# A change to a kernel

A Trainium2 kernel in raw Bass. Each change is traced through the code before it is run; then its result is given, and at the end why.

## The inputs

From the reference program:

~~~python
D_MODEL = 2048
BATCH = 1
SEQ = 256
DEPTH = 1
N_MIXERS = 2
N_META = 16
CONV_WIDTH = 31
HEAD_DIM = 64
N_HEADS = D_MODEL // HEAD_DIM
N_KV_HEADS = N_HEADS // 8
GROUP = N_HEADS // N_KV_HEADS
WINDOW = 128
BLOCK = 128
N_BUCKETS = 32
MAX_DISTANCE = 128
D_FF = ((8 * D_MODEL + 3 * 256 - 1) // (3 * 256)) * 256
QKV_WIDTH = (N_HEADS + 2 * N_KV_HEADS) * HEAD_DIM
RMS_EPS = 1e-6
LN_EPS = 1e-5
NEG_INF = -1e30
CHUNK = 64
CONV_WIDTH_2 = 1024
CONV_K = 3
SGU_WIDTH = 1024
SGU_HEADS = 8
SGU_HEAD_DIM = SGU_WIDTH // SGU_HEADS
SGU_BLOCK = 128
N_BRANCH = 2
IN_COLS = 3 * CONV_WIDTH_2 + 2 * SGU_WIDTH + N_BRANCH * D_MODEL
N_GROUPS = 4
EXPERTS_PER_GROUP = 4
N_EXPERTS = N_GROUPS * EXPERTS_PER_GROUP
TOP_K_INNER = 2
D_EXPERT = D_MODEL // 4
EPS = 1e-6
_drawn_inputs = setup_inputs
def setup_inputs(seed=0):
    out = dict(first_inputs(seed))
    for name, value in second_inputs(seed + 1).items():
        if name != "x":
            out[name + "_2"] = value
    return out
def setup_inputs(seed=0):
    import zlib
    import numpy as np
    out = dict(_drawn_inputs(seed))
    spreads = {}
    factors = {'norm_ffn_post': 3.191,
     'norm_mix_g_2': 3.529,
     'sgu_ln_g_2': 8.0,
     'sgu_ln_b_2': 29.941,
     'sgu_b_s_2': 6.987,
     'norm_ffn_g_2': 4.716,
     'b_router_group_2': 4.571,
     'b_router_expert_2': 64.0,
     'norm_final_g_2': 7.892}
    for name, (base, spread) in spreads.items():
        noise = np.random.default_rng([zlib.crc32(name.encode()), seed]).standard_normal(out[name].shape)
        drawn = base * np.exp(spread * noise) if base else spread * noise
        out[name] = jnp.asarray(drawn.astype(out[name].dtype))
    for name, factor in factors.items():
        out[name] = (out[name] * factor).astype(out[name].dtype)
    return out
~~~

## The kernel

This version passes the check below. Parts that the changes do not touch are left out, as marked.

~~~python
from contextlib import ExitStack, contextmanager
import concourse.bass as bass
from concourse import mybir
ALU = mybir.AluOpType
ACT = mybir.ActivationFunctionType
AX_X = mybir.AxisListType.X
F32 = mybir.dt.float32
F32R = mybir.dt.float32r
BF16 = mybir.dt.bfloat16
I32 = mybir.dt.int32
P = 128
PANEL = 2048
RING = 4
BANK = 512
ds = bass.ds
class Tally:
    def __init__(self, sem):
        self.sem, self.base, self.k = sem, 0, 0
    def mark(self, instruction):
        instruction.then_inc(self.sem, 1)
        self.k += 1
    def wait(self, eng, back=0):
        eng.wait_ge(self.sem, self.base + (self.k - back))
@contextmanager
def rounds(eng, count, *counted):
    before = [t.k for t, _ in counted]
    assert all(isinstance(t.base, int) and t.base == 0 for t, _ in counted)
    with eng.Fori(0, count) as i:
        for t, per in counted:
            t.base = i * per
        yield i
    for (t, per), k in zip(counted, before):
        assert t.k == k + per, (t.k - k, per)
        t.base, t.k = 0, k + per * count
# ... lines 35 to 41 left out
):
    D = x.shape[2]
    T = x.shape[1]
    META = meta_tokens.shape[0]
    TM = META + T
    KT = D // P
    TOK = T // P
    NC = D // BANK
    FF = ffn_w_down.shape[1]
    FT = FF // P
    TAPS = conv_w_dw.shape[1]
    PAD = TAPS - 1 - META
    EXT = PAD + TM
    CW = conv_w_2.shape[2]
    CT = CW // P
    SW = sgu_ln_g_2.shape[1]
    HEADS = sgu_w_s_2.shape[1]
    SBLK = sgu_w_s_2.shape[2]
    HALF = SBLK // 2
    GROUPS = w_router_group_2.shape[2]
    EXPERTS = w_exp_gate_2.shape[1]
    PER = EXPERTS // GROUPS
    DE = w_exp_gate_2.shape[3]
    ET = DE // P
    RMS_EPS, LN_EPS, EPS = 1e-6, 1e-5, 1e-6
    GELU_A = 1.5957691216057308
    GELU_B = GELU_A * 0.044715
    assert T == 2 * P and D == PANEL and SW == HEADS * P and SBLK == P and PAD >= 0 and CW == SW
    A = 0
    B = A + 2 * KT
    C = B + KT
    DN = C + 2 * FT
    ZV = DN + FT
    CH = ZV + 8
    BG = CH + 2 * CT
    U = BG + CT
    GT = U + CT
    UP = GT + 2 * KT
    G = UP + 2 * CT
    MOE = G + KT
    JOB = 3 * PER * ET
    S_B, S_D, S_G = 0, KT, KT + FT
    PE_TAPS, PE_TAPS_LAST = 6, TAPS - 1
    F_C, F_E = 0, 2 * FT
    F_UP = F_E + (UP - CH)
    F_END = F_UP + 4 * CT
    ctx = ExitStack()
    with ctx:
        arena_at = -(-nc.sbuf_base // 32) * 32
        def sb(name, shape, dt=F32):
            return ctx.enter_context(nc.sbuf_tensor(name, shape, dt))
        def sem(name):
            return ctx.enter_context(nc.semaphore(name))
        BIG = FT * T
        big = sb("big", [P, BIG])
        MR = 2 * KT * P + 2 * D + 2 * P + 2 * P + 2 * 2 * ET * P
        moe_r = nc.alloc_sbuf_tensor_at("moe_r", [P, MR], F32R, offset=arena_at)
        moe_f = nc.alloc_sbuf_tensor_at("moe_f", [P, BIG - MR], F32, offset=arena_at + 4 * MR)
        raw = sb("raw", [P, RING, PANEL])
        whi = sb("whi", [P, 2, PANEL], F32R)
        wlo = sb("wlo", [P, 2, PANEL], F32R)
        xT = sb("xT", [P, KT * 2 * TM], F32R)
        h = sb("h", [P, TOK, D])
        tmp = sb("tmp", [P, TOK, D])
        gB = sb("gB", [P, D])
        act = sb("act", [P, 2, 2, T], F32R)
        vT = sb("vT", [P, 6, P])
        ident = sb("ident", [P, P])
        ones = sb("ones", [P, P])
        wsT = sb("wsT", [P, HEADS, P])
# ... lines 112 to 118 left out
        ps = ctx.enter_context(nc.psum_tensor("ps", [P, 8, BANK], F32))
# ... lines 120 to 123 left out
        uext = big[:, 0:KT * EXT].rearrange("p (k c) -> p k c", k=KT)
# ... lines 125 to 130 left out
        UT = 2 * KT
# ... lines 132 to 155 left out
        V_DW = P
        V_CW2 = 5 * P
        vcol = vT[:, :, :].rearrange("p r c -> p (r c)")
        diag = tmp[:, :, :].rearrange("p t (k c) -> p (t k) c", c=P)
        SSQ, SS, RT, RS, MV, BN, SLOTW = 0, 8, 12, 16, 20, 24, 48
        EPS_AT, LN_EPS_AT, WARM = 88, 89, 90
        OHG = TOK * (GROUPS + EXPERTS) + 2 + 2 * 4 * TOK
        GATE = OHG + 4 * 4 * TOK
# ... lines 164 to 192 left out
        diag_ready = sem("diag_ready")
        pe_taps = sem("pe_taps")
        conv_done = sem("conv_done")
# ... lines 196 to 268 left out
            def panel(n, s, src, rows, first=False):
                slot = s % RING
                if not first:
                    if isinstance(n, int) and n + s - RING < B:
                        sp.wait_ge(lo_pool, n + s - RING + 1)
                    else:
                        sp.wait_ge(lo_ready, n + (s - RING - B + 1))
                dst = raw[:, slot, :].rearrange("p (k c) -> p k c", c=rows)
                sp.dma_start(dst, src).then_inc(raw_in[slot], 16)
            def columns(w, c, width=P):
                return w[:, ds(c, width)].rearrange("(k p) n -> p k n", p=P)
            def rows_of(w, r):
                return w[ds(r, P), :].rearrange("(a p) n -> p a n", p=P)
# ... lines 282 to 344 left out
            def expert_in(w, n, s0, e):
                for q in range(4):
                    src = w[ds(e * D + q * (ET * P), ET * P), :].rearrange("(k p) f -> p k f", p=P)
                    panel(n, s0 + q, src, DE)
            def expert_down(n, s0, e):
                for r in range(ET):
                    panel(n, s0 + r, w_exp_d[ds(e * DE + r * P, P), :].rearrange("(a p) n -> p a n", p=P), D)
            def job(n, e0):
                expert_in(w_exp_g, n, 0, e0)
                expert_in(w_exp_u, n, 4, e0)
                with sp.Fori(0, PER - 1) as e:
                    expert_in(w_exp_g, n + e * 12, 8, e0 + e + 1)
                    expert_in(w_exp_u, n + e * 12, 12, e0 + e + 1)
                    expert_down(n + e * 12, 16, e0 + e)
                expert_down(n, JOB - 4, e0 + (PER - 1))
# ... lines 360 to 371 left out
        def _(pool):
# ... lines 373 to 375 left out
            pool.memset(zrow[:, :], 0.0).then_inc(ones_ready, 1)
            own.wait(pool)
            pool.affine_select(out=ident[:, :], in_=ident[:, :], compare_op=ALU.not_equal, fill=1.0, base=0,
                               pattern=[[-1, P]], channel_multiplier=1).then_inc(ident_ready, 1)
            pool.wait_ge(ssq_ready, 3)
            pool.memset(uext[:, :, 0:PAD], 0.0).then_inc(pad_ready, 1)
            with pool.Fori(0, KT // 2) as r:
                n = r * 4
# ... lines 384 to 400 left out
            for t in range(TOK):
                pool.wait_ge(v_norm, t + 1)
                own.mark(pool.tensor_tensor(vbuf[:, t, :], vbuf[:, t, :], gB[:, 0:SW], ALU.mult))
                own.wait(pool)
                pool.tensor_tensor(vbuf[:, t, :], vbuf[:, t, :], gB[:, SW:2 * SW], ALU.add).then_inc(v_ready, 1)
            pool.wait_ge(v_ready, 2)
            pool.dma_start(gB[:, :], norm_ffn_g_2.to_broadcast([P, D])).then_inc(gain_in, 16)
# ... lines 408 to 415 left out
            own.mark(pool.memset(wsT[:, 0, :], 1.0))
            own.wait(pool)
            pool.affine_select(out=wsT[:, 0, :], in_=wsT[:, 0, :], compare_op=ALU.is_gt, fill=0.0, base=0,
                               pattern=[[1, P]], channel_multiplier=-1).then_inc(tri_ready, 1)
# ... lines 420 to 423 left out
        def _(a):
            own = Tally(act_own)
            fn = nc.scalar.activation
            def hi(n, s, s_slot=None):
                if not (isinstance(n, int) and n + s < 2):
                    a.wait_ge(mm_done, n + (s - 1))
                a.wait_ge(raw_in[s % RING], n * 4 + (16 * (s // RING) + 16))
                fn(whi[:, s % 2, :], raw[:, s % RING, :], ACT.Copy).then_inc(hi_ready, 1)
            def root(src, dst, scale, eps):
                fn(dst, src, ACT.Sqrt, bias=eps, scale=scale).then_inc(root_ready, 1)
            def warm(q):
                fn(st[:, WARM + q:WARM + q + 1], st[:, EPS_AT:EPS_AT + 1], ACT.Sqrt)
            def squares(src, t, rows_in=P):
                fn(tiles[0:rows_in, 8 * t:8 * t + 8, :].rearrange("p k c -> p (k c)"), src, ACT.Square,
                   accum_out=st[0:rows_in, SS + t:SS + t + 1]).then_inc(ssq_ready, 1)
# ... lines 439 to 445 left out
            a.wait_ge(x_in[1], 16)
            squares(h[:, 1, :], 1)
            a.wait_ge(ssq_ready, 3)
            root(st[:, SS:SS + 3], st[:, RT:RT + 3], 1.0 / D, st[:, EPS_AT:EPS_AT + 1])
            a.wait_ge(scale_ready, 1)
            fn(tmp[:, 0, :], h[:, 0, :], ACT.Copy, scale=st[:, RS:RS + 1]).then_inc(xn_ready, 1)
            hi(0, 0)
            a.dma_start(wst, sgu_w_s_2[0].rearrange("h i j -> i h j")).then_inc(ws_in, 16)
            a.dma_start(wr[:, :, 0:GROUPS], w_router_group_2[0].rearrange("(k p) g -> p k g", p=P)).then_inc(wr_in, 16)
            a.dma_start(wr[:, :, GROUPS:GROUPS + EXPERTS],
                        w_router_expert_2[0].rearrange("(k p) g -> p k g", p=P)).then_inc(wr_in, 16)
            a.wait_ge(vec_ready, 1)
            for k in range(KT):
                a.wait_ge(turned, k + 1)
                fn(xTA[:, k, 0:TM], ps[:, k % 4, 0:TM], ACT.Copy,
                   scale=vcol[:, V_PRE + k:V_PRE + k + 1]).then_inc(xhi_ready, 1)
            hi(0, 1)
            def a_group(g):
                for s in range(4):
                    m = s // 2
                    if s % 2:
                        a.wait_ge(glu_done, g * 2 + (m + 2 - 1))
                    hi(g * 4, s + 2)
                    if s % 2:
                        fn(sgA[:, m, :], ps[:, 4 + s, 0:TM], ACT.Sigmoid,
                           bias=vcol[:, ds(g * 2 + (V_BIN + KT + m), 1)]).then_inc(sig_a, 1)
            def diagonals(g, count):
                a.wait_ge(pe_taps, g)
                for tap in range(TAPS - count, TAPS):
                    fn(diag[:, tap, :], ident[:, :], ACT.Copy,
                       scale=vcol[:, ds(g * 2 + (V_DW + tap * KT + 1), 1)]).then_inc(diag_ready, 1)
            with a.Fori(0, KT // 2 - 1) as g:
                a_group(g)
                diagonals(g, PE_TAPS)
            a_group(KT // 2 - 1)
            diagonals(KT // 2 - 1, PE_TAPS_LAST)
            for q in range(4):
                a.wait_ge(cent, q + 1)
                fn(tmp[:, q // 2, (q % 2) * 4 * T:(q % 2 + 1) * 4 * T],
                   cv[:, 4 * q:4 * q + 4, :].rearrange("p k c -> p (k c)"), ACT.Square).then_inc(sq_done, 1)
            a.wait_ge(ws_turned, 1)
            for b in range(2):
                fn(wsT[:, 4 * b:4 * b + 4, :].rearrange("p h i -> p (h i)"), ps[:, 2 + b, :], ACT.Copy).then_inc(ws_ready, 1)
            a.wait_ge(sums_done, 2)
            root(ps[:, 1, 0:T], rstdb, 1.0 / D, st[:, LN_EPS_AT:LN_EPS_AT + 1])
            def silu_tile(j, s):
                a.wait_ge(z_ready, j + (s + 1))
                a.wait_ge(u_ready, j + (s - 1 + 2))
                fn(sg[:, s % 2, :], xs[:, s % 2, :], ACT.Sigmoid).then_inc(zs_ready, 1)
            def split_act(src, step, s, panel, ready=None):
                if ready is not None:
                    a.wait_ge(ready[0], ready[1])
                if panel is not None:
                    a.wait_ge(mm_done, panel - 1)
                fn(act[:, s % 2, 0, :], src, ACT.Copy).then_inc(act_hi, 1)
            def tile_of(v, j, s):
                if isinstance(j, int):
                    return v[:, j + s, :]
                return v[:, ds(j + s, 1), :].rearrange("p a c -> p (a c)")
# ... lines 505 to 510 left out
            def b_group(j, last=False):
                for s in range(4):
                    if not (last and s == 3):
                        hi(j + B, s + 2)
                    if not (last and s >= 2):
                        split_act(xs[:, s % 2, :], S_B, s, None, (u_ready, j + (s + 3 + 2)))
                    if not last:
                        silu_tile(j, s + 4)
# ... lines 519 to 540 left out
            def pre(ssq_at, added, n=None):
                for t in range(TOK):
                    if t and n is not None:
                        hi(n, 1)
                    a.wait_ge(add_done, added - 4 * (TOK - 1 - t))
                    fn(tmp[:, t, :], h[:, t, :], ACT.Square, accum_out=st[:, SS + t:SS + t + 1]).then_inc(ssq_ready, 1)
                    a.wait_ge(ssq_ready, ssq_at + t + 1)
                    root(st[:, SS + t:SS + t + 1], st[:, RT + t:RT + t + 1], 1.0 / D, st[:, EPS_AT:EPS_AT + 1])
            def turn(count, gain, bank):
                for k in range(KT):
                    a.wait_ge(turned, KT * count + k + 1 + (k + 1) % 2)
                    b = bank + k // 2 % 4
                    fn(xT5[:, k, 0:T], ps[:, b, k % 2 * T:k % 2 * T + T], ACT.Copy,
                       scale=vcol[:, gain + k:gain + k + 1]).then_inc(xhi_ready, 1)
            post(0, C)
            turn(1, V_FPRE, 0)
            def half(f, s, bank):
                a.wait_ge(feat_free, f + (s + 4 - 1))
                fn(t1[:, s % 2, :], ps[:, bank, T:2 * T], ACT.Copy).then_inc(feat_half, 1)
            with a.Fori(0, FT // 2) as g:
                for s in range(4):
# ... lines 562 to 569 left out
                def group(j, last=False):
                    for s in range(4):
                        if not (last and s == 3):
                            hi(j + n0, s + 2)
                        if not (last and s >= 2):
                            split_act(tile_of(src, j, s + 2), step, s, None)
# ... lines 576 to 594 left out
            def halves(n0, f0, count):
                with a.Fori(0, (count) // 4) as r:
                    j = r * 4
                    for s in range(4):
                        a.wait_ge(mm_done, j + (n0 + s + 1))
                        half(j + f0, s, 4 + s)
                        hi(j + n0, s + 2)
# ... lines 602 to 625 left out
            for q in range(4):
                src = yc if q < 2 else tiles[:, UT:UT + CT, :]
                k = (q % 2) * 4
                if q == 2:
                    a.wait_ge(ys_ready, CT)
                fn(xT5[:, 4 * q:4 * q + 4, 0:T], src[:, k:k + 4, :], ACT.Copy).then_inc(pair_hi, 1)
            with a.Fori(0, (2 * CT) // 4) as r:
                j = r * 4
# ... lines 634 to 638 left out
            for s in range(2):
                a.wait_ge(fused_done, 1)
                fn(act[:, s, 0, :], tiles[:, s, :], ACT.Copy).then_inc(act_hi, 1)
            def g_group(j, last=False):
                for s in range(4):
                    if not (last and s >= 2):
                        hi(j + G, s + 2)
                        split_act(tile_of(tiles, j, s + 2), S_G, s, None)
# ... lines 647 to 651 left out
            for t in range(TOK):
                a.wait_ge(xn_ready, 7 + t + 1)
                fn(tH[:, t, :], tmp[:, t, :], ACT.Copy).then_inc(thi_ready, 1)
            for q in range(8):
                a.wait_ge(tt_turned, q + 1)
                fn(tiles[:, 2 * q:2 * q + 2, :].rearrange("p k c -> p (k c)"), ps[:, q, :], ACT.Copy).then_inc(tt_ready, 1)
            a.wait_ge(r_shift, 1)
            fn(st[:, 64:72], st[:, 56:64], ACT.Exp).then_inc(r_exp, 1)
# ... lines 660 to 663 left out
            def gathered(count, q):
                a.wait_ge(gath_done, count + (q + 1))
                fn(tok_rows[:, q * BANK:(q + 1) * BANK], ps[:, 0, :], ACT.Copy).then_inc(rows_ready, 1)
            def gathered_hi(count, q):
                a.wait_ge(rows_turned, count + (q + 1))
                fn(xg[:, 0, 4 * q:4 * q + 4, :].rearrange("p k c -> p (k c)"), ps[:, 3 - 2 * (q % 2), :], ACT.Copy).then_inc(xg_hi, 1)
            def turned_hi(count, dst):
                a.wait_ge(hid_turned, count)
                fn(dst[:, 0, :, :].rearrange("p k c -> p (k c)"), ps[:, 2, :], ACT.Copy).then_inc(hT_hi, 1)
            def result_hi():
                for c in range(NC):
                    fn(yh[:, 0, c * BANK:(c + 1) * BANK], ps[:, 4 + c, :], ACT.Copy).then_inc(y_hi, 1)
            def silu_gate():
                fn(gsl, ps[:, 0, :], ACT.Sigmoid).then_inc(sig_g, 1)
# ... lines 678 to 680 left out
            with a.Fori(0, jobs) as jb:
# ... lines 682 to 690 left out
                a.wait_ge(slot_done, jb + 1)
                fn(SelT, ps[:, 3, 0:2 * P].rearrange("p (t c) -> p t c", t=TOK), ACT.Copy).then_inc(selT_ready, 1)
                fn(st[:, SLOTW:SLOTW + PER], ps[:, 3, 2 * P:2 * P + PER], ACT.Copy).then_inc(selT_ready, 1)
                def gate_up(n, s0, turn_at):
                    for q in range(6):
                        hi(n, s0 + q)
                    turned_hi(turn_at, hT)
                    silu_gate()
                    hi(n, s0 + 6)
                    hi(n, s0 + 7)
# ... lines 701 to 725 left out
        def _(v):
            own = Tally(dve_own)
            V = nc.vector
            def lo(n, s):
                v.wait_ge(hi_ready, n + (s + 1))
                V.tensor_tensor(wlo[:, s % 2, :], raw[:, s % RING, :], whi[:, s % 2, :], ALU.subtract).then_inc(lo_ready, 1)
            def flat(x3):
                return x3.rearrange("p k c -> p (k c)")
            def tile_of(t, j, s):
                if isinstance(j, int):
                    return t[:, j + s, :]
                return t[:, ds(j + s, 1), :].rearrange("p a c -> p (a c)")
            V.memset(st[:, 0:EPS_AT], 0.0).then_inc(var_ready, 1)
            V.memset(st[:, EPS_AT:EPS_AT + 1], RMS_EPS).then_inc(var_ready, 1)
            V.memset(st[:, LN_EPS_AT:LN_EPS_AT + 1], LN_EPS).then_inc(var_ready, 1)
            v.wait_ge(vec_turned, 1)
            V.tensor_copy(flat(vT[:, 0:4, :]), ps[:, 0, :])
            V.tensor_copy(vT[:, 4, 0:TAPS * KT - 3 * P], ps[:, 1, 0:TAPS * KT - 3 * P])
            V.tensor_copy(vT[:, 5, 0:3 * CT], ps[:, 1, P:P + 3 * CT]).then_inc(vec_ready, 1)
            v.wait_ge(root_ready, 1)
            V.reciprocal(st[:, RS:RS + 3], st[:, RT:RT + 3]).then_inc(scale_ready, 1)
            v.wait_ge(scale_ready, 1)
            V.tensor_scalar(tmp[:, 1, :], h[:, 1, :], st[:, RS + 1:RS + 2], None, ALU.mult).then_inc(xn_ready, 1)
            V.tensor_scalar(gB[0:META, :], gB[0:META, :], st[0:META, RS + 2:RS + 3], None, ALU.mult).then_inc(xn_ready, 1)
            for k in range(KT):
                v.wait_ge(xhi_ready, k + 1)
                V.scalar_tensor_tensor(out=xTA[:, k, TM:2 * TM], in0=ps[:, k % 4, 0:TM],
                                       scalar=vcol[:, V_PRE + k:V_PRE + k + 1], in1=xTA[:, k, 0:TM],
                                       op0=ALU.mult, op1=ALU.subtract).then_inc(xlo_ready, 1)
            v.sem_inc(glu_done, 2)
            v.wait_ge(pad_ready, 1)
            def conv_pair(g, taken):
                for m in range(2):
                    v.wait_ge(sig_a, g * 2 + (m + 1))
                    V.scalar_tensor_tensor(out=uext[:, ds(g * 2 + m, 1), PAD:EXT].rearrange("p a c -> p (a c)"),
                                           in0=ps[:, 4 + 2 * m, 0:TM], scalar=vcol[:, ds(g * 2 + (V_BIN + m), 1)],
                                           in1=sgA[:, m, :], op0=ALU.add, op1=ALU.mult).then_inc(glu_done, 1)
                dsts = [cv[:, ds(g * 2 + m, 1), :].rearrange("p a c -> p (a c)") for m in range(2)]
                for tap in range(TAPS):
                    for m in range(2 if tap < TAPS - taken else 1):
                        src = uext[:, ds(g * 2 + m, 1), tap:tap + T].rearrange("p a c -> p (a c)")
                        w = vcol[:, ds(g * 2 + (V_DW + tap * KT + m), 1)]
                        if tap == 0:
                            v.wait_ge(glu_done, g * 2 + (m + 1 + 2))
                            ins = V.tensor_scalar(dsts[m], src, w, vcol[:, ds(g * 2 + (V_BDW + m), 1)], ALU.mult, ALU.add)
                        else:
                            own.wait(v, 1 if m or tap <= TAPS - taken else 0)
                            ins = V.scalar_tensor_tensor(out=dsts[m], in0=src, scalar=w, in1=dsts[m], op0=ALU.mult, op1=ALU.add)
                        if tap == TAPS - 1:
                            ins.then_inc(conv_done, 1)
                        else:
                            own.mark(ins)
                own.wait(v)
                v.wait_ge(pe_taps, g + 1)
                V.tensor_tensor(dsts[1], dsts[1], ps[:, 2, 0:T], ALU.add).then_inc(conv_done, 1)
            with rounds(v, KT // 2 - 1, (own, 2 * TAPS - 1 - PE_TAPS)) as g:
                conv_pair(g, PE_TAPS)
            conv_pair(KT // 2 - 1, PE_TAPS_LAST)
            lo(B, 0)
            lo(B, 1)
            v.wait_ge(sums_done, 1)
            own.mark(V.tensor_scalar(meanb, ps[:, 0, 0:T], 1.0 / D, None, ALU.mult))
            own.wait(v)
            for q in range(4):
                V.tensor_tensor(cv[:, 4 * q:4 * q + 4, :], cv[:, 4 * q:4 * q + 4, :],
                                meanb.rearrange("p (a c) -> p a c", a=1).to_broadcast([P, 4, T]), ALU.subtract).then_inc(cent, 1)
            v.wait_ge(root_ready, 2)
            own.mark(V.reciprocal(rstdb, rstdb))
            own.wait(v)
            v.sem_inc(u_ready, 2)
            def norm_tile(j, s):
                t = xs[:, s % 2, :]
                if not (isinstance(j, int) and j + s < 2):
                    v.wait_ge(act_lo, j + (s - 1))
                own.mark(V.tensor_tensor(t, tile_of(cv, j, s), rstdb, ALU.mult))
                own.wait(v)
                gcol = vcol[:, ds(j + (V_LG + s), 1)]
                bcol = vcol[:, ds(j + (V_LB + s), 1)]
                V.tensor_scalar(t, t, gcol, bcol, ALU.mult, ALU.add).then_inc(z_ready, 1)
            def silu_tile(j, s):
                v.wait_ge(zs_ready, j + (s + 1))
                t = xs[:, s % 2, :]
                V.tensor_tensor(t, t, sg[:, s % 2, :], ALU.mult).then_inc(u_ready, 1)
            def split_act(src, s, count):
                v.wait_ge(act_hi, count)
                V.tensor_tensor(act[:, s % 2, 1, :], src, act[:, s % 2, 0, :], ALU.subtract).then_inc(act_lo, 1)
# ... lines 812 to 816 left out
            def b_group(j, last=False):
                for s in range(4):
                    if not (last and s >= 2):
                        split_act(xs[:, s % 2, :], s, j + (S_B + s + 3))
                    if not last:
                        norm_tile(j, s + 4)
                    if not (last and s == 3):
                        lo(j + B, s + 2)
                    if not last:
                        silu_tile(j, s + 4)
# ... lines 827 to 831 left out
            def post(q, gain, n):
                v.wait_ge(gain_in, gain)
                for t in range(TOK):
# ... lines 835 to 843 left out
                    own.mark(V.reciprocal(st[:, RS + t:RS + t + 1], st[:, RT + t:RT + t + 1]))
                    own.wait(v)
                    v.wait_ge(post_done, 8 * q + NC * (t + 1))
                    V.scalar_tensor_tensor(out=h[:, t, :], in0=tmp[:, t, :], scalar=st[:, RS + t:RS + t + 1],
                                           in1=h[:, t, :], op0=ALU.mult, op1=ALU.add).then_inc(add_done, 4)
                pre(3 + 10 * q + 8, 2 + 4 * q + 2)
                lo(n, 1)
            def total(q, t):
                v.wait_ge(ssq_ready, 3 + 10 * q + NC * (t + 1))
                V.reduce_sum(st[:, SS + t:SS + t + 1], st[:, SSQ + NC * t:SSQ + NC * (t + 1)], AX_X).then_inc(var_ready, 1)
            def pre(ssq_at, root_at, gain=None):
                for t in range(TOK):
                    v.wait_ge(ssq_ready, ssq_at + t + 1)
                    v.wait_ge(root_ready, root_at + t + 1)
                    own.mark(V.reciprocal(st[:, RS + t:RS + t + 1], st[:, RT + t:RT + t + 1]))
                    own.wait(v)
                    if gain is None:
                        V.tensor_scalar(tmp[:, t, :], h[:, t, :], st[:, RS + t:RS + t + 1], None, ALU.mult).then_inc(xn_ready, 1)
                    else:
                        v.wait_ge(gain_in, gain)
                        V.scalar_tensor_tensor(out=tmp[:, t, :], in0=h[:, t, :], scalar=st[:, RS + t:RS + t + 1],
                                               in1=gB[:, :], op0=ALU.mult, op1=ALU.mult).then_inc(xn_ready, 1)
            def turn(count, gain, bank):
                for k in range(KT):
                    v.wait_ge(xhi_ready, KT * count + k + 1 + (k + 1) % 2)
                    b = bank + k // 2 % 4
                    V.scalar_tensor_tensor(out=xT5[:, k, T:2 * T], in0=ps[:, b, k % 2 * T:k % 2 * T + T],
                                           scalar=vcol[:, gain + k:gain + k + 1], in1=xT5[:, k, 0:T],
                                           op0=ALU.mult, op1=ALU.subtract).then_inc(xlo_ready, 1)
# ... lines 873 to 876 left out
            def joined(f, s, bank, dst):
                v.wait_ge(feat_half, f + (s + 1))
                V.tensor_tensor(dst, ps[:, bank, 0:T], t1[:, s % 2, :], ALU.add).then_inc(feat_free, 1)
            with rounds(v, FT // 2, (own, 2)) as g:
                for s in range(4):
# ... lines 882 to 885 left out
                    if s % 2:
                        v.wait_ge(sig_c, g * 2 + (s // 2 + 1))
                        own.mark(V.tensor_tensor(sg[:, s // 2, :], sg[:, s // 2, :], xs[:, s // 2, :], ALU.mult))
                        own.wait(v)
                        v.wait_ge(feat_free, g * 4 + (F_C + s + 5))
                        V.tensor_tensor(tile_of(tiles, g * 2, s // 2), sg[:, s // 2, :], xs[:, 2, :], ALU.mult).then_inc(hid_ready, 1)
            def rows(n0, src, step, count):
                def group(j, last=False):
                    for s in range(4):
                        if not (last and s >= 2):
                            split_act(tile_of(src, j, s + 2), s, j + (step + s + 3))
                        if not (last and s == 3):
                            lo(j + n0, s + 2)
# ... lines 899 to 909 left out
            for b in range(4):
                v.wait_ge(vsq, b + 1)
                t = vscr[:, b * BANK:(b + 1) * BANK]
                own.mark(V.tensor_scalar(t, t, GELU_B, GELU_A, ALU.mult, ALU.add))
                own.wait(v)
                V.tensor_tensor(t, t, ps[:, b, :], ALU.mult).then_inc(varg, 1)
            for b in range(4):
# ... lines 917 to 919 left out
            for t in range(TOK):
                v.wait_ge(v_free, 2 * t + 2)
                for c in range(2):
                    own.mark(V.bn_stats(st[:, BN + 12 * t + 6 * c:BN + 12 * t + 6 * c + 6], vbuf[:, t, c * BANK:(c + 1) * BANK]))
                own.wait(v)
                V.bn_aggr(st[:, MV + 2 * t:MV + 2 * t + 2], st[:, BN + 12 * t:BN + 12 * t + 12].rearrange("p (a c) -> p a c", a=2)).then_inc(var_ready, 1)
                v.wait_ge(root_ready, 10 + t + 1)
                own.mark(V.reciprocal(st[:, RS + t:RS + t + 1], st[:, RT + t:RT + t + 1]))
                own.wait(v)
                V.tensor_scalar(vbuf[:, t, :], vbuf[:, t, :], st[:, MV + 2 * t:MV + 2 * t + 1],
                                st[:, RS + t:RS + t + 1], ALU.subtract, ALU.mult).then_inc(v_norm, 1)
            own.mark(V.memset(pext[:, :, 0:2], 0.0))
            own.wait(v)
            with rounds(v, CT // 2, (own, 8)) as g:
                for s in range(4):
# ... lines 935 to 937 left out
                    if s % 2:
                        v.wait_ge(feat_free, g * 4 + (F_E + s + 5))
                        own.mark(V.tensor_tensor(pext[:, m, 2:T + 2], xs[:, m, :], xs[:, 2, :], ALU.mult))
                        own.wait(v)
                        y = tile_of(yc, g * 2, m)
                        def w(tap):
                            return vcol[:, ds(g * 2 + (V_CW2 + tap * CT + m), 1)]
                        own.mark(V.tensor_scalar(y, pext[:, m, 0:T], w(0), None, ALU.mult))
                        for tap in (1, 2):
                            own.wait(v)
                            own.mark(V.scalar_tensor_tensor(out=y, in0=pext[:, m, tap:tap + T], scalar=w(tap), in1=y,
                                                            op0=ALU.mult, op1=ALU.add))
            own.wait(v)
            with rounds(v, CT // 4, (own, 4)) as r:
                for s in range(4):
                    f = F_E + BG - CH
                    own.wait(v, 1)
                    joined(r * 4 + f, s, 4 + s, xs[:, s % 2, :])
                    lo(r * 4 + BG, s + 2)
# ... lines 957 to 961 left out
            for b in range(4):
                V.tensor_tensor(vmb[:, b * BANK:(b + 1) * BANK].rearrange("p (h n i) -> p h n i", h=2, n=TOK),
                                ps[:, b, :].rearrange("p (h n i) -> p h n i", h=2, n=TOK),
                                bsB[:, 2 * b:2 * b + 2, :].rearrange("p h (a i) -> p h a i", a=1).to_broadcast([P, 2, TOK, P]),
                                ALU.add).then_inc(vm_ready, 1)
            v.sem_inc(ut_ready, 2)
            own.wait(v)
            with rounds(v, CT // 4, (own, 4)) as r:
                for s in range(4):
# ... lines 971 to 976 left out
                    own.mark(V.tensor_scalar(t, t, GELU_B, GELU_A, ALU.mult, ALU.add))
                    own.wait(v)
                    V.tensor_tensor(t, t, xs[:, s % 2, :], ALU.mult).then_inc(uarg, 1)
                    v.wait_ge(usig, r * 4 + (s + 1))
# ... lines 981 to 1013 left out
            def g_rows():
                def group(j, last=False):
                    for s in range(4):
                        if not (last and s >= 2):
                            split_act(tile_of(tiles, j, s + 2), s, j + (S_G + s + 3))
                            lo(j + G, s + 2)
                for s in range(2):
                    split_act(tiles[:, s, :], s, S_G + s + 1)
                with v.Fori(0, (KT - 4) // 4) as r:
                    j = r * 4
                    group(j)
                group(KT - 4, last=True)
# ... lines 1026 to 1035 left out
            R = wk[:, 0:512]
            at = [0]
            def cols(n, shape=None):
                r = R[:, at[0]:at[0] + n]
                at[0] += n
                return r
            def step(ins):
                own.mark(ins)
                own.wait(v)
            NL = GROUPS + EXPERTS
# ... lines 1046 to 1067 left out
            def bc(x2, n):
                return x2.rearrange("p (t a) -> p t a", a=1).to_broadcast([P, TOK, n])
# ... lines 1070 to 1073 left out
            def first_max(oh, d):
                step(V.tensor_scalar(eq, d, 0.0, None, ALU.is_equal))
                step(V.tensor_tensor(eq, eq, pri, ALU.mult))
                step(V.reduce_max(mx, eq, AX_X))
                step(V.tensor_tensor(oh, eq, bc(mx, 4), ALU.is_equal))
# ... lines 1079 to 1127 left out
            def select(jb):
                for t in range(TOK):
                    V.tensor_scalar(Sel[:, t, :], iota, slot[:, t, ds(jb, 1)], None, ALU.is_equal).then_inc(sel_ready, 1)
            def gathered_lo(count, q):
                v.wait_ge(xg_hi, count + (q + 1))
                V.tensor_tensor(flat(xg[:, 1, 4 * q:4 * q + 4, :]), ps[:, 3 - 2 * (q % 2), :], flat(xg[:, 0, 4 * q:4 * q + 4, :]),
                                ALU.subtract).then_inc(xg_lo, 1)
            def turned_lo(count, dst):
                v.wait_ge(hT_hi, count)
                V.tensor_tensor(flat(dst[:, 1, :, :]), ps[:, 2, :], flat(dst[:, 0, :, :]), ALU.subtract).then_inc(hT_lo, 1)
            def result_lo(count, chunks=range(NC)):
                for c in chunks:
                    v.wait_ge(y_hi, count + (c + 1))
                    V.tensor_tensor(yh[:, 1, c * BANK:(c + 1) * BANK], ps[:, 4 + c, :], yh[:, 0, c * BANK:(c + 1) * BANK],
                                    ALU.subtract).then_inc(y_lo, 1)
            def take(t, count, chunks=range(NC), bank=4):
                for c in chunks:
                    v.wait_ge(scat_done, count + (NC * t + c + 1))
                    hc = h[:, t, c * BANK:(c + 1) * BANK]
                    V.tensor_tensor(hc, hc, ps[:, bank + c, :], ALU.add).then_inc(add_done, 1)
            def silu_gate(count):
                v.wait_ge(sig_g, count)
                V.tensor_tensor(gsl, gsl, ps[:, 0, :], ALU.mult).then_inc(gsl_ready, 1)
            def hidden(n, last, weight, count):
                v.wait_ge(mm_done, n + last)
                v.wait_ge(gsl_ready, count)
                V.scalar_tensor_tensor(out=hid, in0=ps[:, 1, :], scalar=st[:, ds(weight, 1)],
                                       in1=gsl, op0=ALU.mult, op1=ALU.mult).then_inc(hid_e, 1)
# ... lines 1156 to 1181 left out
                def gate_up(n, s0, count, turn_at):
                    for q in range(6):
                        lo(n, s0 + q)
                    turned_lo(turn_at, hT)
                    silu_gate(count)
                    lo(n, s0 + 6)
                    lo(n, s0 + 7)
# ... lines 1189 to 1209 left out
            for t in range(TOK):
                v.wait_ge(root_ready, 14 + t + 1)
                own.mark(V.reciprocal(st[:, RS + t:RS + t + 1], st[:, RT + t:RT + t + 1]))
                own.wait(v)
                v.wait_ge(gain_in, 112)
                V.scalar_tensor_tensor(out=tmp[:, t, :], in0=h[:, t, :], scalar=st[:, RS + t:RS + t + 1],
                                       in1=gB[:, :], op0=ALU.mult, op1=ALU.mult).then_inc(fin_ready, 1)
        @block.tensor
        def _(pe):
# ... lines 1219 to 1227 left out
            def a_hi_products(k, slot, bank):
                w = whi[:, slot, k * P:(k + 1) * P]
                mm(ps[:, bank, 0:TM], w, xTA[:, k, 0:TM], start=(k == 0), stop=False)
                mm(ps[:, bank, 0:TM], w, xTA[:, k, TM:2 * TM], start=False, stop=False)
# ... lines 1232 to 1244 left out
            def sums(first, count, bank, src):
                for k in range(count):
                    i = mm(ps[:, bank, 0:T], ones[:, :], src(first, k), start=False, stop=True, skip_group_check=True)
                return i
            def open_bank(bank, width=BANK):
                return mm(ps[:, bank, 0:width], zrow[:, 0:P], zrow[:, 0:width], start=True, stop=True)
            def a_group(g, first=False):
                for s in range(4):
                    bank = 4 + s
                    if not first:
                        pe.wait_ge(glu_done, g * 2 + (s // 2 - 2 + 1 + 2))
                    if not (first and s == 0):
                        pe.wait_ge(hi_ready, g * 4 + (s + 1))
                        for k in range(KT):
                            a_hi_products(k, s % 2, bank)
                    pe.wait_ge(lo_pool, g * 4 + (s + 1))
                    for k in range(KT):
                        i = mm(ps[:, bank, 0:TM], wlo[:, s % 2, k * P:(k + 1) * P], xTA[:, k, 0:TM],
                               start=False, stop=(k == KT - 1))
                    i.then_inc(mm_done, 1)
                    if s == 1 and not first:
                        conv_taps(g, -1, PE_TAPS)
                if not first:
                    conv_sums(g, -2)
            def conv_taps(g, back, count):
                pe.wait_ge(glu_done, g * 2 + (2 * back + 2 + 2))
                pe.wait_ge(conv_done, g * 2 + 2 * back)
                for q in range(count):
                    tap = TAPS - count + q
                    pe.wait_ge(diag_ready, g * PE_TAPS + (back * PE_TAPS + q + 1))
                    src = uext[:, ds(g * 2 + (2 * back + 1), 1), tap:tap + T].rearrange("p a c -> p (a c)")
                    i = mm(ps[:, 2, 0:T], diag[:, tap, :], src, start=(q == 0), stop=(q == count - 1))
                i.then_inc(pe_taps, 1)
            def conv_sums(g, at):
                pe.wait_ge(conv_done, g * 2 + (at + 2))
                for m in range(2):
                    src = cv[:, ds(g * 2 + (at + m), 1), :].rearrange("p a c -> p (a c)")
                    i = mm(ps[:, 0, 0:T], ones[:, :], src, start=False, stop=True, skip_group_check=True)
                return i
            a_group(0, first=True)
            open_bank(0, T)
            open_bank(1, T)
            with pe.Fori(1, KT // 2) as g:
                a_group(g)
            conv_taps(KT // 2, -1, PE_TAPS_LAST)
            conv_sums(KT // 2, -2).then_inc(sums_done, 1)
            pe.wait_ge(ws_in, 16)
            for hd in range(HEADS):
                t = tr(ps[:, 2 + hd // 4, (hd % 4) * P:(hd % 4 + 1) * P], wst[:, hd, :], ident[:, :])
            t.then_inc(ws_turned, 1)
            for q in range(4):
                pe.wait_ge(sq_done, q + 1)
                for k in range(4):
                    at = (q % 2) * 4 * T + k * T
                    i = mm(ps[:, 1, 0:T], ones[:, :], tmp[:, q // 2, at:at + T], start=False, stop=True, skip_group_check=True)
            i.then_inc(sums_done, 1)
            pe.wait_ge(gain_in, 16)
            pe.wait_ge(root_ready, 2)
            pe.wait_ge(glu_done, KT + 2)
            for t in range(TOK):
# ... lines 1305 to 1310 left out
                def all_banks(part, w):
                    for t in range(TOK):
                        for c in range(NC):
                            i = mm(ps[:, t * NC + c, :], act[:, s % 2, part, t * P:(t + 1) * P],
                                   w[:, s % 2, c * BANK:(c + 1) * BANK], start=False, stop=True, skip_group_check=True)
                    return i
# ... lines 1317 to 1335 left out
            def row_stage(n0, step, count):
                with pe.Fori(0, (count - 4) // 4) as r:
                    j = r * 4
                    for s in range(4):
                        row_panel(j + n0, s, j + (step + s + 1))
                for s in range(3):
                    row_panel(n0 + count - 4, s, step + count - 4 + s + 1)
                last_row_panel(n0 + count - 4, 3, step + count)
            row_stage(B, S_B, KT)
            def turn(count, bank):
                pe.wait_ge(xn_ready, 3 + 2 * count)
                for q in range(KT // 2):
                    if q >= 4:
                        pe.wait_ge(xlo_ready, KT * count + 2 * (q - 3))
                    for k in range(2):
                        for t in range(TOK):
                            at = (2 * q + k) * P
                            i = tr(ps[:, bank + q % 4, k * T + t * P:k * T + (t + 1) * P], tmp[:, t, at:at + P], ident[:, :])
                    i.then_inc(turned, 2)
# ... lines 1355 to 1370 left out
            def feature_stage(n0, f0, count, fresh=None):
                peeled = 0 if fresh is None else 1
                for s in range(4 * peeled):
                    feature_panel(n0, s, f0 + s + 1, 4 + s, fresh=None if s else fresh).then_inc(mm_done, 1)
                with pe.Fori(peeled, (count) // 4) as r:
                    j = r * 4
                    for s in range(4):
                        feature_panel(j + n0, s, j + (f0 + s + 1), 4 + s).then_inc(mm_done, 1)
# ... lines 1379 to 1388 left out
                def banks(o, w):
                    for t in range(TOK):
                        for c in range(2):
                            for k in range(2):
                                i = mm(ps[:, 2 * t + c, :], xT5[:, 2 * q + k, o * T + t * P:o * T + (t + 1) * P],
                                       w[:, q % 2, k * SW + c * BANK:k * SW + (c + 1) * BANK],
                                       start=False, stop=True, skip_group_check=True)
                    return i
# ... lines 1397 to 1436 left out
            NL = GROUPS + EXPERTS
# ... lines 1438 to 1450 left out
            mm(ps[:, 1, 8:12], ones[:, :], ohg[:, 0:4], start=True, stop=False)
            mm(ps[:, 1, 8:12], ones[:, :], ohg[:, 4:8], start=False, stop=True).then_inc(rank_done, 1)
            pe.wait_ge(jobs_ready, 1)
            pe.wait_ge(tlo_ready, 2)
            jobs = nc.tensor.value_load(sti[0:1, 0:1], min_val=GROUPS, max_val=GROUPS + 1)
            gates = wk[:, GATE:GATE + 8]
            def gather(count, q):
                pe.wait_ge(rows_ready, count + q)
                for t in range(TOK):
                    for src in (tH, tL):
                        i = mm(ps[:, 0, :], Sel[:, t, :], src[:, t, q * BANK:(q + 1) * BANK],
                               start=(t == 0 and src is tH), stop=(t == TOK - 1 and src is tL))
                i.then_inc(gath_done, 1)
            def turn_rows(count, q):
                pe.wait_ge(rows_ready, count + (q + 1))
                if q >= 2:
                    pe.wait_ge(xg_lo, count + q - 1)
                for k in range(4):
                    i = tr(ps[:, 3 - 2 * (q % 2), k * P:(k + 1) * P], tok_rows[:, (4 * q + k) * P:(4 * q + k + 1) * P], ident[:, :])
                i.then_inc(rows_turned, 1)
            def in_panel(n, s, q, bank):
                pe.wait_ge(hi_ready, n + (s + 1))
                for o in range(2):
                    for k in range(4):
                        mm(ps[:, bank, :], xg[:, o, 4 * q + k, :], whi[:, s % 2, k * DE:(k + 1) * DE],
                           start=(q == 0 and o == 0 and k == 0), stop=False)
                pe.wait_ge(lo_ready, n + (s + 1 - B))
                for k in range(4):
                    i = mm(ps[:, bank, :], xg[:, 0, 4 * q + k, :], wlo[:, s % 2, k * DE:(k + 1) * DE],
                           start=False, stop=(q == 3 and k == 3))
                i.then_inc(mm_done, 1)
            def expert_in(n, s0, bank):
                for q in range(4):
                    in_panel(n, s0 + q, q, bank)
            def down_panel(n, s, r, src):
                def banks(o, w):
                    for c in range(NC):
                        i = mm(ps[:, 4 + c, :], src[:, o, r, :], w[:, s % 2, c * BANK:(c + 1) * BANK],
                               start=False, stop=True, skip_group_check=True)
                    return i
                pe.wait_ge(hi_ready, n + (s + 1))
                banks(0, whi)
                banks(1, whi)
                pe.wait_ge(lo_ready, n + (s + 1 - B))
                banks(0, wlo).then_inc(mm_done, 1)
            def turn_hidden(count):
                pe.wait_ge(hid_e, count)
                for k in range(ET):
                    i = tr(ps[:, 2, k * P:(k + 1) * P], hid[:, k * P:(k + 1) * P], ident[:, :])
                i.then_inc(hid_turned, 1)
            def scatter(t, bank, chunks=range(NC)):
                for c in chunks:
                    mm(ps[:, bank + c, :], SelT[:, t, :], yh[:, 0, c * BANK:(c + 1) * BANK], start=True, stop=False)
                    mm(ps[:, bank + c, :], SelT[:, t, :], yh[:, 1, c * BANK:(c + 1) * BANK],
                       start=False, stop=True).then_inc(scat_done, 1)
# ... lines 1506 to 1534 left out
                def gate_up(n, s0, count):
                    pe.wait_ge(gsl_ready, count)
                    expert_in(n, s0, 0)
                    turn_hidden(count)
                    expert_in(n, s0 + 4, 1)
# ... lines 1540 to 1567 left out
_INS = ['x', 'meta_tokens', 'conv_w_in', 'conv_b_in', 'conv_w_dw', 'conv_b_dw', 'conv_ln_g', 'conv_ln_b',
# ... lines 1569 to 1573 left out
def kernel(**inputs):
# ... lines 1575 to 1579 left out
    for name in _INS:
        a = np.ascontiguousarray(inputs[name])
        arrays[f"in_{name}"] = a
        args.append(nc.dram_tensor(f"in_{name}", a.shape, mybir.dt.from_np(a.dtype), kind="ExternalInput").ap())
    o = nc.dram_tensor("out", inputs["x"].shape, F32, kind="ExternalOutput").ap()
# ... lines 1585 to 1588 left out
~~~

## The check

Each version is built for the chip and then run in the instruction-level simulator with its race detector on. The run must end, and the outputs must be finite and agree with the reference within bounds. A version can fail by a data race, a semaphore race, a deadlock, NaN or inf, wrong values, a read of memory that it has not written, or a refusal by the build. The simulator fills memory that was never written with NaN and refuses most reads of bytes that still belong to an earlier tile. The race detector takes semaphore waits and drains, with what follows from them, as order. Queue order serves between TensorE's matmuls and transposes, except in the row-tile case below; on another engine it does not order a compute instruction's write after an earlier compute instruction's read, whatever the distance. It also counts as data races, when nothing orders them, two engines on one PSUM bank and 32-partition quadrant, reads included; two matmuls from different row tiles of one tiling mode into one bank and quadrant; and two Pool instructions in which different Q7 cores both read or both write the same 16 partitions, the cores being counted from each operand's start partition. A wait on an engine's compute instruction covers its earlier compute instructions. Most reads of SBUF or PSUM bytes last written under another tensor's name are refused, padding included.

## Change 1, to the kernel above

~~~diff
--- before.py
+++ after.py
@@ -81,7 +81,7 @@
     MOE = G + KT
     JOB = 3 * PER * ET
     S_B, S_D, S_G = 0, KT, KT + FT
-    PE_TAPS, PE_TAPS_LAST = 6, TAPS - 1
+    PE_TAPS, PE_TAPS_LAST = 2, TAPS // 2
     F_C, F_E = 0, 2 * FT
     F_UP = F_E + (UP - CH)
     F_END = F_UP + 4 * CT
@@ -470,10 +470,12 @@
                         fn(sgA[:, m, :], ps[:, 4 + s, 0:TM], ACT.Sigmoid,
                            bias=vcol[:, ds(g * 2 + (V_BIN + KT + m), 1)]).then_inc(sig_a, 1)
             def diagonals(g, count):
-                a.wait_ge(pe_taps, g)
-                for tap in range(TAPS - count, TAPS):
-                    fn(diag[:, tap, :], ident[:, :], ACT.Copy,
-                       scale=vcol[:, ds(g * 2 + (V_DW + tap * KT + 1), 1)]).then_inc(diag_ready, 1)
+                a.wait_ge(pe_taps, g * 2)
+                for m in range(2):
+                    for q in range(count):
+                        tap = TAPS - count + q
+                        fn(diag[:, m * KT + q, :], ident[:, :], ACT.Copy,
+                           scale=vcol[:, ds(g * 2 + (V_DW + tap * KT + m), 1)]).then_inc(diag_ready, 1)
             with a.Fori(0, KT // 2 - 1) as g:
                 a_group(g)
                 diagonals(g, PE_TAPS)
@@ -761,24 +763,22 @@
                                            in0=ps[:, 4 + 2 * m, 0:TM], scalar=vcol[:, ds(g * 2 + (V_BIN + m), 1)],
                                            in1=sgA[:, m, :], op0=ALU.add, op1=ALU.mult).then_inc(glu_done, 1)
                 dsts = [cv[:, ds(g * 2 + m, 1), :].rearrange("p a c -> p (a c)") for m in range(2)]
-                for tap in range(TAPS):
-                    for m in range(2 if tap < TAPS - taken else 1):
+                for tap in range(TAPS - taken):
+                    for m in range(2):
                         src = uext[:, ds(g * 2 + m, 1), tap:tap + T].rearrange("p a c -> p (a c)")
                         w = vcol[:, ds(g * 2 + (V_DW + tap * KT + m), 1)]
                         if tap == 0:
                             v.wait_ge(glu_done, g * 2 + (m + 1 + 2))
                             ins = V.tensor_scalar(dsts[m], src, w, vcol[:, ds(g * 2 + (V_BDW + m), 1)], ALU.mult, ALU.add)
                         else:
-                            own.wait(v, 1 if m or tap <= TAPS - taken else 0)
+                            own.wait(v, 1)
                             ins = V.scalar_tensor_tensor(out=dsts[m], in0=src, scalar=w, in1=dsts[m], op0=ALU.mult, op1=ALU.add)
-                        if tap == TAPS - 1:
-                            ins.then_inc(conv_done, 1)
-                        else:
-                            own.mark(ins)
+                        own.mark(ins)
                 own.wait(v)
-                v.wait_ge(pe_taps, g + 1)
-                V.tensor_tensor(dsts[1], dsts[1], ps[:, 2, 0:T], ALU.add).then_inc(conv_done, 1)
-            with rounds(v, KT // 2 - 1, (own, 2 * TAPS - 1 - PE_TAPS)) as g:
+                for m in range(2):
+                    v.wait_ge(pe_taps, g * 2 + (m + 1))
+                    V.tensor_tensor(dsts[m], dsts[m], ps[:, 2 + m, 0:T], ALU.add).then_inc(conv_done, 1)
+            with rounds(v, KT // 2 - 1, (own, 2 * (TAPS - PE_TAPS))) as g:
                 conv_pair(g, PE_TAPS)
             conv_pair(KT // 2 - 1, PE_TAPS_LAST)
             lo(B, 0)
@@ -1269,12 +1269,13 @@
             def conv_taps(g, back, count):
                 pe.wait_ge(glu_done, g * 2 + (2 * back + 2 + 2))
                 pe.wait_ge(conv_done, g * 2 + 2 * back)
-                for q in range(count):
-                    tap = TAPS - count + q
-                    pe.wait_ge(diag_ready, g * PE_TAPS + (back * PE_TAPS + q + 1))
-                    src = uext[:, ds(g * 2 + (2 * back + 1), 1), tap:tap + T].rearrange("p a c -> p (a c)")
-                    i = mm(ps[:, 2, 0:T], diag[:, tap, :], src, start=(q == 0), stop=(q == count - 1))
-                i.then_inc(pe_taps, 1)
+                for m in range(2):
+                    for q in range(count):
+                        tap = TAPS - count + q
+                        pe.wait_ge(diag_ready, g * (2 * PE_TAPS) + (2 * back * PE_TAPS + m * count + q + 1))
+                        src = uext[:, ds(g * 2 + (2 * back + m), 1), tap:tap + T].rearrange("p a c -> p (a c)")
+                        i = mm(ps[:, 2 + m, 0:T], diag[:, m * KT + q, :], src, start=(q == 0), stop=(q == count - 1))
+                    i.then_inc(pe_taps, 1)
             def conv_sums(g, at):
                 pe.wait_ge(conv_done, g * 2 + (at + 2))
                 for m in range(2):
~~~

### Trace

1. Hunks in diff order.
 - Constants: `PE_TAPS` 6→2, `PE_TAPS_LAST` 30→15 (TAPS is 31).
 - ACT `diagonals`: waits `pe_taps` at `g * 2`, builds diagonals for both channel tiles m in slots `m * KT + q` of `diag` (a view of `tmp`), incrementing `diag_ready`.
 - DVE `conv_pair`: taps 0..TAPS-taken-1 for both tiles, all marked on `own`; then two adds from PSUM banks 2 and 3, each incrementing `conv_done`; `rounds` count becomes 2*(31-2)=58.
 - PE `conv_taps`: loops m and q, writes bank `2 + m`, new `diag_ready` wait, one `pe_taps` increment per m.

2. Sizes. KT=16, TOK=2, T=256, TM=272, META=16, PAD=31-1-16=14, EXT=286. `diag` has 2*16=32 slots of 128 columns. Loop groups use slots 0, 1, 16, 17; the last group uses 0..14 and 16..30, all within 32, with no overlap of m=0 and m=1 because 15 ≤ 16. The tap read reaches column 30+256=286=EXT, in range. The weight column reaches V_DW+30*16+15=623, below 768.

3. Counts on `diag_ready`. ACT issues 4 per loop trip: 4, 8, ..., 28 after g=0..6. PE at g=1 waits `1*4 + (-4 + m*2 + q + 1)`, that is 1, 2, 3, 4, in the same m-then-q order in which ACT issues. At g=4 it waits 13..16, made by ACT's g=3. At g=7 it waits 25..28. The last call, g=8 with count 15, waits 32-4+m*15+q+1 = 29..58; ACT's last call adds 30 to 28, so 58. The base keeps PE_TAPS while m uses `count`, which is the correct mix.

4. Counts on `pe_taps`. Each `conv_taps` gives 2. PE g=1 serves group 0 (values 1, 2), g=7 serves group 6 (13, 14), and the final call group 7 (15, 16). DVE waits `g * 2 + (m + 1)`: group 0 waits 1, 2; group 3 waits 7, 8; group 7 waits 15, 16. ACT waits 2g: group 0 waits 0, group 1 waits 2, group 7 waits 14. Each equals what the preceding groups give, so slots are rewritten only after PE has read them.

5. Counts on `conv_done`. Before, group g gave one from the last tap of tile 0 and one from the add. Now the two adds give it: still 2 per group. `conv_sums(g, -2)` waits 2g, so both tiles of group g-1 are complete before PE reads `cv`. The final one waits 16. Nothing in the printed code waits on an odd value.

6. Does the DVE tally hold? Every trip marks 29*2=58, equal to the `rounds` argument, so the assertion holds; the last call marks 32 outside. At tap 1, m=0, k=2 and `own.wait(v, 1)` demands 1: tap 0 of tile 0 is complete. At tap 1, m=1, k=3 demands 2: tap 0 of tile 1. The pattern is the same at each later tap, and `own.wait(v)` before the adds covers both finals. The Trainium skill's Vector engine page warns that a same-engine read after write needs a semaphore; each one here has it.

7. Is bank 3 free when PE starts writing it? It held transposes for k=3, 7, 11, 15, read by ACT and DVE. The first write is in `conv_taps` at g=1, after `glu_done` ≥ 2-2+4 = 4. The initial `v.sem_inc(glu_done, 2)` gives only 2; the other two come from group 0's `scalar_tensor_tensor` instructions, queued after DVE's xlo loop, which itself waited `xhi_ready` 16. Both ACT's and DVE's reads of bank 3 are therefore covered. Closed.

8. Reuse of banks 2 and 3 between groups. PE at g waits `conv_done` ≥ 2(g-1), so the adds of groups up to g-2 have read their banks. While PE writes bank 3 for m=1, DVE may read bank 2 for m=0: different banks, which the Trainium skill's PSUM page says run clean. The adds wait on the increment attached to each bank's last matmul. The `a_group` products use banks 4..7, and sums use 0 and 1. The `wst` transposes into banks 2 and 3 follow the last `conv_sums`, which waited 16; both DVE reads are done.

9. Accumulation flags. Within each m, `start=(q == 0)` opens a bank of its own and nothing else accumulates in bank 2 or 3 between first and last q. Clearing bank 3's bits cannot touch the sums in bank 0. Fifteen or two products close with `stop` at q=count-1. Each add takes one PSUM and one SBUF input, as that page requires.

10. Slots 0, 1 lie in `tmp[:, 0, :]`, which the loop did not touch before. ACT wrote it with the normalised x, PE transposes read it, and ACT waits `turned` up to 16 before the loop, so both the old write and the reads are ordered. DVE's write of `tmp[:, 1, :]` reaches ACT through `xn_ready` and `turned`. Lines naming some views are left out. Could another live buffer sit in slots 0 or 1? The old last group already overwrote slots 1..30, and the squares later overwrite all of `tmp`; no printed buffer lives there during the loop. The squares wait `cent`, which follows `sums_done`, which follows all tap matmuls.

11. Newly read bytes: `uext` rows for m=0 read by PE. DVE writes both rows, and `glu_done` ≥ 2g+2 at PE covers both; the pad columns come from Pool, and DVE waited `pad_ready` before its glu writes. The final PE reads precede `sums_done`, on which DVE waits before later work on the arena. `ident` is ordered for ACT through PE's transposes and `turned`; `vcol` by `vec_ready`.

12. Cycle check. ACT's `diagonals(g)` waits on PE's `conv_taps(g)`, which needs `diag_ready` 4g, issued in ACT's previous trip, plus `glu_done` 2g+2 and `conv_done` 2g-2. DVE's group g-1 waits `pe_taps` only after its glu writes and taps, so PE has what it needs. PE's `conv_sums(g)` waits for group g-1's adds after its own `conv_taps(g)` was queued. For the tail, ACT's `diagonals(7)` waits 14, from PE's g=7, whose `conv_taps` comes before the last panels; then PE's final call gets 58. No cycle.

13. Values. Loop groups: DVE sums taps 0..28 with bias, PE taps 29, 30. Last group: DVE 0..15, PE 16..30. Each diagonal carries column V_DW+tap*16+2g+m, matching row 2g+m. Every tap appears once per tile, and the fp32 diagonal product is of the same kind as before.

14. Weighing: no fault was found. The riskiest new access is the PE write into bank 3 at g=1 over the last start-up transpose; `pe.wait_ge(glu_done, g * 2 + (2 * back + 2 + 2))` closes it. Next is the ACT write of slots 0 and 1, closed by the `turned` waits. What remains is an unseen view over `tmp`. The forecast is a pass.

Verdict before the run: it passes the check (chance of passing: 94 in 100).

### Result

The version passed the check.

## Why change 1 passed

A near version failed with a data race:

~~~text
PsumBankConflict: PSUM bank conflict (core 0): DVE READ(ps) and the earlier PE WRITE(ps) both use PSUM bank 2, partitions 0-31, and nothing orders them: the earlier instruction is PE instruction #348 and engine DVE is only synchronized with PE instructions through #346.
Prior Instruction I-5937 :  PE Matmult out=[dt.float32@ps_set+1280:[[4096, 128], [1, 256]]] in=[dt.float32@big_set:R[PE_tmp_5935][[11264, 128], [1, 256]], dt.float32@tmp_set+2176:[[4096, 128], [1, 128]]] start_tensor_calc=False stop_tensor_calc=True tile_size=(128, 128) tile_position=(0, 0)  update:S[pe_taps]++1
[cut]
~~~

From that version to this one:

~~~diff
--- before.py
+++ after.py
@@ -778,5 +778,5 @@
                 for m in range(2):
                     v.wait_ge(pe_taps, g * 2 + (m + 1))
-                    V.tensor_tensor(dsts[m], dsts[m], ps[:, 2, m * T:(m + 1) * T], ALU.add).then_inc(conv_done, 1)
+                    V.tensor_tensor(dsts[m], dsts[m], ps[:, 2 + m, 0:T], ALU.add).then_inc(conv_done, 1)
             with rounds(v, KT // 2 - 1, (own, 2 * (TAPS - PE_TAPS))) as g:
                 conv_pair(g, PE_TAPS)
@@ -1275,5 +1275,5 @@
                         pe.wait_ge(diag_ready, g * (2 * PE_TAPS) + (2 * back * PE_TAPS + m * count + q + 1))
                         src = uext[:, ds(g * 2 + (2 * back + m), 1), tap:tap + T].rearrange("p a c -> p (a c)")
-                        i = mm(ps[:, 2, m * T:(m + 1) * T], diag[:, m * KT + q, :], src, start=(q == 0), stop=(q == count - 1))
+                        i = mm(ps[:, 2 + m, 0:T], diag[:, m * KT + q, :], src, start=(q == 0), stop=(q == count - 1))
                     i.then_inc(pe_taps, 1)
             def conv_sums(g, at):
~~~

The add for m=0 is released by `v.wait_ge(pe_taps, g * 2 + (m + 1))`, an odd count reached when PE ends m=0. PE then goes straight on to the m=1 matmuls, so DVE can read while PE writes. Writing to `ps[:, 2 + m, 0:T]` keeps this safe: the read is in bank 2 and the write in bank 3.

The near version put both sums in bank 2, at `m * T:(m + 1) * T`. The message shows it: the PE write at `ps_set+1280` is element 2*512+256, the second half of bank 2, with diagonal slot 2176/128 = 17, that is m=1, q=1. DVE was synchronized through #346 and the write is #348. With two matmuls per tile, #346 fits the end of m=0. The DVE read's columns are not printed; it is likely the m=0 add.

The deciding rule, in the message, the check's text and the Trainium skill's PSUM page, goes by bank and 32-partition quadrant: disjoint columns do not help. That page measures a TensorE write against a VectorE read in one bank as an error with wrong data, so the near version would be at risk on a chip (not run). Before the change bank 2 held one tile, and `v.wait_ge(pe_taps, g + 1)` covered its last matmul.

The trace in hindsight. The forecast was right. Step 8 decided it: it named the overlap of a bank 3 write for m=1 with a bank 2 read for m=0 and closed it by the separate banks. Recounted: `diag_ready` ends at 28+30=58, `pe_taps` and `conv_done` at 16, and the tally at 58 per trip all hold. Step 14 ranked the start-up write of bank 3 first, though the near version broke at step 8's place. Step 10 rested partly on left-out lines, the start-up transposes and any view over `tmp`, and step 11 on the same transposes for `ident`; the pass shows no conflict there in the simulator.

To carry over. When one PSUM result is split into two that are produced and drained in turn with a count each, and nothing orders the first drain and the second product, check that the two use different banks (or 32-partition quadrants); different columns of one bank are not enough.
